# A change to a kernel

A Trainium2 kernel in Tile. Each change is traced through the code before it is run; then its result is given, and at the end why.

## The inputs

From the reference program:

~~~python
D_MODEL = 1024
BATCH = 1
SEQ = 512
DEPTH = 2
N_A_LAYERS = DEPTH // 2
N_B_LAYERS = DEPTH - N_A_LAYERS
N_DENSE_FFN = (DEPTH + 1) // 2
N_MOE_FFN = DEPTH // 2
S5_GROUP = 16
S5_GROUPS = D_MODEL // S5_GROUP
S5_STATE = 64
S5_DT_MIN = 1e-3
S5_DT_MAX = 1e-1
MLA_HEADS = 8
QK_NOPE = 128
QK_ROPE = 64
V_DIM = 128
Q_LORA = 256
KV_LORA = 128
ROPE_THETA = 10000.0
Q_BLOCK = 128
FFN_DIM = 2816
N_EXPERTS = 8
TOP_K = 2
EXPERT_DIM = 3584
ROUTE_BLOCK = 128
ALPHA = (2.0 * DEPTH) ** 0.25
BETA = (8.0 * DEPTH) ** -0.25
LN_EPS = 1e-5
RMS_EPS = 1e-6
kernel_name = 'yoco_s5_mla_moe_deepnorm'
~~~

The reference program's inputs, by name, type and shape:

~~~text
x: float32 [1, 512, 1024]
s5_lam_re: float32 [1, 64, 64]
s5_lam_im: float32 [1, 64, 64]
s5_log_step: float32 [1, 64]
s5_b_re: float32 [1, 64, 64, 16]
s5_b_im: float32 [1, 64, 64, 16]
s5_c_re: float32 [1, 64, 16, 64]
s5_c_im: float32 [1, 64, 16, 64]
s5_d: float32 [1, 1024]
s5_w_glu: float32 [1, 1024, 2048]
mla_q_w_a: float32 [1, 1024, 256]
mla_q_norm: float32 [1, 256]
mla_q_w_b: float32 [1, 256, 1536]
mla_o_w: float32 [1, 1024, 1024]
kv_w_a: float32 [1024, 192]
kv_norm: float32 [128]
kv_w_b: float32 [128, 2048]
ffn_w_in: float32 [1, 1024, 5632]
ffn_w_out: float32 [1, 2816, 1024]
moe_router: float32 [1, 1024, 8]
moe_w_in: float32 [1, 8, 1024, 7168]
moe_w_out: float32 [1, 8, 3584, 1024]
ln_g: float32 [2, 2, 1024]
ln_b: float32 [2, 2, 1024]
~~~

## The kernel

This version passes the check below. Parts that the changes do not touch are left out, as marked.

~~~python
import math
from contextlib import ExitStack
import concourse.bass as bass
import concourse.tile as tile
from concourse import mybir
F = mybir.dt.float32
R = mybir.dt.float32r
H = mybir.dt.float16
I32 = mybir.dt.int32
AF = mybir.ActivationFunctionType
OP = mybir.AluOpType
AX = mybir.AxisListType
D = 1024
KD = 8
SEQ = 512
TT = 4
G, NP, GC = 64, 64, 16
L = 8
NJ = SEQ // L
FFN = 2816
NF = FFN // 128
HEADS = 8
NE = 8
ED = 3584
# ... lines 25 to 32 stand in the diff
XS = 16.0
HS = 16.0
LNS = 608
RSQRT = 519526879.0
class Halves:
    def __init__(self, a, b):
        self.t = [a, b]
    def __getitem__(self, key):
        k = key[1]
        if isinstance(k, slice):
            return self.t[k.start // 4][(key[0], slice(k.start % 4, k.start % 4 + k.stop - k.start)) + key[2:]]
        return self.t[k // 4][(key[0], k % 4) + key[2:]]
class Stream:
# ... lines 46 to 49 left out
    def load(self, upto):
        while self.loaded < min(upto, len(self.chunks)):
# ... lines 52 to 58 left out
    def convert(self, upto, alloc=None, eng=None, scale=None):
        nc = self.k.nc
        eng = eng or nc.vector
        while self.split < min(upto, len(self.chunks)):
            i = self.split
            self.load(i + 1)
            n = max(c[2] for c in self.chunks[i])
            raw = self.raw.pop(i)[:, :n]
            if alloc:
                hi, lo = (t[:, :n] for t in alloc())
            else:
                w = self.k.wp.tile([128, 2, 2048], R, name="wf", tag="wf", bufs=2)
                hi, lo = w[:, 0, :n], w[:, 1, :n]
            parts = len(scale) if scale else 1
            for j in range(parts):
                c = slice(j * n // parts, (j + 1) * n // parts)
                if scale:
                    nc.scalar.activation(hi[:, c], raw[:, c], AF.Copy, scale=scale[j])
                    nc.vector.scalar_tensor_tensor(lo[:, c], raw[:, c], scale[j], hi[:, c].bitcast(F), op0=OP.mult,
                                                   op1=OP.subtract)
                else:
                    nc.scalar.activation(hi[:, c], raw[:, c], AF.Copy)
                    eng.tensor_sub(lo[:, c], raw[:, c], hi[:, c].bitcast(F))
            self.out[i] = (hi, lo)
            self.split += 1
    def get(self, i, ahead=True):
        self.convert(i + (2 if ahead else 1))
        self.load(i + 4)
        return self.out.pop(i)
class Kernel:
# ... lines 89 to 92 left out
    def pool(self, name, side, **kw):
        p = self.tc.alloc_tile_pool(name=name, bufs=1, side=side, **kw)
        self.pools.append(p)
        return p
    def close(self):
        for p in reversed(self.pools):
            if not p._released:
                p.release()
    def dump(self, name, ap):
        if name in self.dev.get("dump", {}):
            self.nc.sync.dma_start(self.dev["dump"][name], ap)
    def consts(self):
        nc = self.nc
        p = self.cp = self.pool("consts", "left")
        jp = p.tile([128, 128], I32, name="jp")
        nc.gpsimd.iota(jp, pattern=[[1, 128]], base=0, channel_multiplier=-1)
        self.ident = p.tile([128, 128], F, name="ident")
# ... lines 110 to 115 stand in the diff
        nc.vector.tensor_scalar(self.before, jp, 0.0, None, op0=OP.is_gt)
        self.ones = p.tile([128, 128], H, name="ones")
        nc.vector.memset(self.ones, 1.0)
        self.sm = self.pool("small", "left")
    def small(self, shape, name, dtype=F, bufs=4):
        return self.sm.tile(shape, dtype, name=name, tag=name, bufs=bufs)
    def rsqrt(self, v, n, mul, add):
        V = self.nc.vector
        h = self.small([128, 4], "rs_h")[:, :n]
        y = self.small([128, 4], "rs_y")[:, :n]
        t = self.small([128, 4], "rs_t")[:, :n]
        V.tensor_scalar(h, v, -0.5 * mul, -0.5 * add, op0=OP.mult, op1=OP.add)
        V.tensor_scalar(y.bitcast(I32), h.bitcast(I32), -0.5, RSQRT, op0=OP.mult, op1=OP.add)
        for _ in range(3):
# ... lines 130 to 136 left out
    def load_gb(self, layer, which):
        g = self.gbp.tile([128, 2, D], F, name="gb", tag="gb", bufs=1)
        for i, n in enumerate(("ln_g", "ln_b")):
            src = self.A[n][layer, which]
            self.nc.gpsimd.dma_start(g[:, i], bass.AP(tensor=src.tensor, offset=src.offset, ap=[[0, 128], [1, D]]))
        self.gb = g
        self.junk = self.gbp.tile([128, D], mybir.dt.bfloat16, name="junk", tag="junk", bufs=1)
    def ln(self, x, sums, cut=LNS):
        nc = self.nc
        V = nc.vector
        nm = self.small([128, 1], "ln_nm")
        if sums.shape[1] == 2:
            V.tensor_scalar(nm, sums[:, 0:1], sums[:, 1:2], -1.0 / D, op0=OP.add, op1=OP.mult)
        else:
            V.tensor_reduce(nm, sums, axis=AX.X, op=OP.add)
            V.tensor_scalar(nm, nm, -1.0 / D, None, op0=OP.mult)
        ss = self.small([128, 1], "ln_ss")
        nc.scalar.activation(self.junk, x, AF.Square, bias=nm, accum_out=ss)
        yield ss
        rs = self.rsqrt(ss, 1, 1.0 / D, 1e-5)
        nb = self.small([128, 1], "ln_nb")
        V.tensor_mul(nb, nm, rs)
        nc.scalar.activation(x, x, AF.Identity, scale=rs, bias=nb)
        yield
        g, b = self.gb[:, 0], self.gb[:, 1]
        for eng, c in ((V, slice(0, cut)), (nc.gpsimd, slice(cut, D))):
            eng.tensor_mul(x[:, c], x[:, c], g[:, c])
            eng.tensor_add(x[:, c], x[:, c], b[:, c])
        yield
    def bank(self, name="ps"):
        return self.ps.tile([128, 512], F, name=name, tag="ps", bufs=8)
    def transpose_tt(self, src, tt):
        nc = self.nc
        for hf in range(2):
# ... lines 171 to 174 left out
            pv = p.rearrange("p (k t) -> p k t", k=4)
# ... lines 176 to 178 left out
    def mm3(self, out, lh, ll, rh, rl, first, last, **kw):
        mm = self.nc.tensor.matmul
        mm(out, lh, rh, start=first, stop=False, **kw)
        mm(out, lh, rl, start=False, stop=False, **kw)
        mm(out, ll, rh, start=False, stop=last, **kw)
# ... lines 184 to 194 left out
    def glu_quarter(self, q, st, before=None):
        acc = [self.bank("glu") for _ in range(TT)]
# ... lines 197 to 205 left out
    def glu_last(self, st):
        ws = [st.get(6), st.get(7, False)]
        ln = []
        for tt in range(TT):
            acc = self.bank("glu")
# ... lines 211 to 223 left out
        first = [st.get(self.c_ffn, False)]
# ... lines 225 to 235 left out
        nc.vector.scalar_tensor_tensor(x, x, ALPHA, sg, op0=OP.mult, op1=OP.add, accum_out=self.lsum[:, tt, q:q + 1])
    def ffn_chunks(self):
        w = self.A["ffn_w_in"][0].rearrange("(k p) (v f) -> p k v f", p=128, v=2)
        c = []
        for f in range(NF):
            c.append([(w[:, :, v, f * 128:(f + 1) * 128], v * 1024, (v + 1) * 1024,
                       lambda d: d.rearrange("p (k f) -> p k f", k=KD)) for v in range(2)])
        w = self.A["ffn_w_out"][0].rearrange("(f p) d -> p f d", p=128)
        for f in range(0, NF, 2):
            c.append([(w[:, f:f + 2], 0, 2048, lambda d: d.rearrange("p (f d) -> p f d", f=2))])
        return c
    def ffn_in(self, st, first):
        for f in range(2):
            self.ffn_f(f, first[f], 0, 256)
            self.transpose_tt(self.X[:, 2 + f], 2 + f)
        for f in range(2):
            self.ffn_f(f, first[f], 256, 512)
        first.clear()
        for f in range(2, NF):
            self.ffn_f(f, st.get(self.c_ffn + f), 0, 512)
    def ffn_f(self, f, w, t0, t1):
        nc = self.nc
        wh, wl = w
        n = t1 - t0
        pg, pu = self.bank()[:, :n], self.bank()[:, :n]
        for v, p in enumerate((pg, pu)):
            for k in range(KD):
                c = slice(v * 1024 + k * 128, v * 1024 + (k + 1) * 128)
                self.mm3(p, wh[:, c], wl[:, c], self.xh[:, k, t0:t1], self.xl[:, k, t0:t1], k == 0, k == KD - 1)
        sg = self.tp.tile([128, 512], F, name="ffn_s", tag="ffn_s", bufs=2)[:, :n]
# ... lines 266 to 272 stand in the diff
        nc.vector.tensor_sub(hl, sg, hh.bitcast(F))
# ... lines 274 to 281 stand in the diff
        for c in range(nchunk - 2):
            w = st.get(self.c_ffn + NF + c)
            h = self.h.pop(c)
            for tt in range(TT):
                self.out_mms(acc[tt], h, tt, w, c == 0, False)
        w = [st.get(self.c_ffn + NF + c, c == nchunk - 2) for c in (nchunk - 2, nchunk - 1)]
        hs = [self.h.pop(c) for c in (nchunk - 2, nchunk - 1)]
        for tt in range(TT):
            for i in range(2):
                self.out_mms(acc[tt], hs[i], tt, w[i], False, i == 1)
            yield acc[tt]
    def out_mms(self, acc, a, tt, w, first, last):
        ts = slice(tt * 128, (tt + 1) * 128)
        for k in range(2):
            for hf in range(2):
                s = slice(k * D + hf * 512, k * D + (hf + 1) * 512)
                self.mm3(acc[hf], a[0][:, k, ts], a[1][:, k, ts], w[0][:, s], w[1][:, s], first and k == 0, last and k == 1)
    def residual(self, tt, acc):
        sums = self.small([128, 2], "res_s")
        for hf in range(2):
            x = self.X[:, tt, hf * 512:(hf + 1) * 512]
            self.nc.vector.scalar_tensor_tensor(x, x, ALPHA, acc[hf], op0=OP.mult, op1=OP.add,
                                                accum_out=sums[:, hf:hf + 1])
        return self.ln(self.X[:, tt], sums)
    def mla_chunks(self):
# ... lines 307 to 309 left out
        for kk in range(2):
            c.append([(wk[:, 4 * kk:4 * kk + 4], 0, 768, lambda d: d.rearrange("p (k n) -> p k n", k=4)),
                      (wq[:, 4 * kk:4 * kk + 4], 768, 1792, lambda d: d.rearrange("p (k n) -> p k n", k=4))])
        wb = self.A["mla_q_w_b"][0].rearrange("(k p) (h n) -> p k h n", p=128, n=192)
        c.append([(wb[:, k, :, 128:192], k * 512, (k + 1) * 512, lambda d: d.rearrange("p (h n) -> p h n", n=64))
                  for k in range(2)])
        c.append([(wb[:, k, :, 0:128], k * 1024, (k + 1) * 1024, lambda d: d.rearrange("p (h n) -> p h n", n=128))
                  for k in range(2)])
        w = self.A["kv_w_b"].rearrange("p (h v n) -> p h v n", h=HEADS, v=2)
        for v in range(2):
            c.append([(w[:, :, v], 0, 1024, lambda d: d.rearrange("p (h n) -> p h n", h=HEADS))])
        w = self.A["mla_o_w"][0].rearrange("(f p) d -> p f d", p=128)
        for f in range(0, HEADS, 2):
            c.append([(w[:, f:f + 2], 0, 2048, lambda d: d.rearrange("p (f d) -> p f d", f=2))])
        return c
    def mla_setup(self):
# ... lines 326 to 328 left out
        nc.sync.dma_start(self.cs, self.A["rope"].rearrange("(t p) v n -> p t v n", p=128))
        self.gq = mp.tile([128, 3], F, name="gq")
        q = self.A["mla_q_norm"]
        nc.sync.dma_start(self.gq[:, 0:2], bass.AP(tensor=q.tensor, offset=q.offset, ap=[[1, 128], [128, 2]]))
        kvn = self.A["kv_norm"]
        nc.sync.dma_start(self.gq[:, 2:3], bass.AP(tensor=kvn.tensor, offset=kvn.offset, ap=[[1, 128], [1, 1]]))
        nc.gpsimd.tensor_scalar(self.gq[:, 0:2], self.gq[:, 0:2], 1.0 / math.sqrt(192.0), None, op0=OP.mult)
# ... lines 336 to 342 stand in the diff
        p = self.bank()
        ts = slice(tt * 128, (tt + 1) * 128)
        for k in range(KD):
            for c0, c1, n, base in ((0, 192, 192, 0), (192, 448, 256, 768)):
                wh, wl = wa[k // 4]
                o = base + (k % 4) * n
                self.mm3(p[:, c0:c1], self.xh[:, k, ts], self.xl[:, k, ts], wh[:, o:o + n], wl[:, o:o + n],
                         k == 0 and c0 == 0, k == KD - 1, skip_group_check=True)
        b = tt % 2
        n4 = self.nt[:, b * 512:(b + 1) * 512]
        kr = self.nt[:, 1024 + b * 256:1024 + (b + 1) * 256].rearrange("p (i v n) -> p i v n", i=4, v=2)
        ss = self.small([128, 2], "ss")
        nc.scalar.activation(self.junk[:, :128], p[:, :128], AF.Square, scale=128.0 ** -0.5, accum_out=ss[:, 0:1])
        nc.scalar.activation(self.junk[:, :256], p[:, 192:448], AF.Square, scale=1.0 / 16.0, accum_out=ss[:, 1:2])
        nc.scalar.activation(kr[:, 0], p[:, 128:192].rearrange("p (v n) -> p v n", v=2), AF.Copy)
        rs = self.rsqrt(ss, 2, 1.0, 1e-6)
# ... lines 359 to 363 left out
        sw = bass.AP(tensor=k2.tensor, offset=k2.offset + 32, ap=[k2.ap[0], [-32, 2], [1, 32]])
# ... lines 365 to 370 left out
    def mla_a2(self, tt, n4):
# ... lines 372 to 376 left out
        pv = p.rearrange("p (k t) -> p k t", k=4)
        nc.scalar.activation(self.ch[:, :, ts], pv, AF.Copy)
        nc.vector.tensor_sub(self.cl[:, :, ts], pv, self.ch[:, :, ts].bitcast(F))
    def mla_rope_q(self, tt, w):
# ... lines 381 to 388 left out
        q4, t2 = (r[:, i * 512:(i + 1) * 512].rearrange("p (h v n) -> p h v n", h=HEADS, v=2) for i in range(2))
# ... lines 390 to 404 left out
        for hf in range(2):
# ... lines 406 to 414 left out
        for tt in range(TT):
# ... lines 416 to 465 left out
    def mla_pt(self, qb):
# ... lines 467 to 471 left out
        pv = p.rearrange("p (k t) -> p k t", k=4)[:, :qb + 1]
# ... lines 473 to 476 left out
    def mla_pv(self, h):
# ... lines 478 to 480 left out
        ph, pl = (t.rearrange("p (k t) -> p k t", k=4) for t in self.pt)
# ... lines 482 to 484 left out
        for kb in range(1, 4):
            s = slice(kb * 128, 512)
            self.mm3(p[:, s], vh[:, kb, hs], vl[:, kb, hs], ph[:, kb, s], pl[:, kb, s], False, False,
                     skip_group_check=True)
# ... lines 489 to 492 left out
    def mla(self, st):
        nc = self.nc
        c0 = self.c_mla
        X = self.X
        ln = []
        for tt, acc in enumerate(self.ffn_out(st)):
# ... lines 499 to 511 left out
        next(ln[3])
# ... lines 513 to 516 left out
        def a2(tt):
            self.mla_a2(tt, n4.pop(tt))
        a(0)
        self.transpose_tt(X[:, 2], 2)
        a(1)
        st.convert(c0 + 3, scale=[self.gq[:, k:k + 1] for k in range(2)])
        wr = st.out.pop(c0 + 2)
        a2(0)
        self.transpose_tt(X[:, 3], 3)
# ... lines 526 to 530 left out
        self.dump("x2", X)
        st.convert(c0 + 4, scale=[self.gq[:, k:k + 1] for k in range(2)])
        wq = st.out.pop(c0 + 3)
        a2(2)
        self.mla_rope_q(1, wr)
        self.mla_rope_t(0)
        a2(3)
        self.nt = None
        st.load(c0 + 6)
        def halves(low):
# ... lines 541 to 547 stand in the diff
        self.mla_rope_t(1)
        self.mla_rope_q(3, wr)
        del wr
        qk = self.mla_qk(0, wq, wk)
        self.mla_rope_t(2)
        self.xh.t[1] = self.xl.t[1] = None
        self.v = {}
        self.mla_v(0, [self.big.tile([128, 2048], R, name="v0", tag="r8", bufs=6) for _ in range(2)], wv)
        self.mla_v(1, [self.slot("v1") for _ in range(2)], wv)
        del wv
        self.mla_rope_t(3)
        self.rq = None
        self.pt = [self.slot("pt", low=True) for _ in range(2)]
        ep = self.pool("softmax", "left")
        self.e = [ep.tile([128, (qb + 1) * 128], F, name=f"e{qb}") for qb in range(TT)]
        st.load(c0 + 8)
        soft = []
        for h in range(HEADS + 1):
            if h == HEADS:
                wq = wk = qk = self.qa = self.ch = self.cl = None
            for qb in range(TT):
                if h:
                    low = self.mla_pt(qb)
                soft = [m for m in soft if next(m)]
                if h:
                    low()
                if h < HEADS:
                    soft.append(self.mla_soft(qb, self.mla_scores(h, qb, qk)))
                    next(soft[-1])
# ... lines 577 to 580 left out
                self.s5_xt(1)
            if h:
                self.mla_pv(h - 1)
            if h == 1:
                st.convert(c0 + 7)
                st.load(c0 + 9)
            if h == HEADS - 2:
                wq = wk = None
# ... lines 589 to 595 stand in the diff
        wo = [st.out.pop(c0 + 6 + i) for i in range(4)]
        self.route_setup()
        self.lg = None
        for tt in range(TT):
            if tt == 2:
                self.route_tt(0)
            if tt == 3:
                self.route_tt(1)
            acc = [self.bank() for _ in range(2)]
            for c in range(4):
                self.out_mms(acc, (self.xh[:, 2 * c:2 * c + 2], self.xl[:, 2 * c:2 * c + 2]), tt, wo[c], c == 0, c == 3)
            for _ in self.residual(tt, acc):
                pass
        wo.clear()
        self.route_tt(2)
        self.route_tt(3)
        self.dump("x3", X)
    def route_setup(self):
        nc = self.nc
        self.wr = self.mp.tile([128, KD, NE], F, name="wr")
        nc.sync.dma_start(self.wr, self.A["moe_router"][0].rearrange("(k p) e -> p k e", p=128))
        self.xfh, self.xfl = (self.slot(n, H, low=True).rearrange("p (t d) -> p t d", t=TT) for n in ("xfh", "xfl"))
        self.x3t = self.slot("x3t", F).rearrange("p (b k t) -> p b k t", b=2, k=KD)
    def route_tt(self, tt):
        nc = self.nc
        if self.lg is None:
            self.lg = self.bank("lg")
        lg = self.lg
        x = self.X[:, tt]
        xt = self.x3t[:, tt % 2]
        for hf in range(2):
# ... lines 627 to 630 left out
            pv = p.rearrange("p (k t) -> p k t", k=4)
# ... lines 632 to 639 left out
    def route(self, lg):
        nc = self.nc
        p = self.rp
        V = nc.vector
        bc = lambda a, s: a.to_broadcast(s)
# ... lines 645 to 651 left out
        s3 = [128, TT, NE]
        def t3(name):
            return p.tile(s3, F, name=name)
        def t2(name, n=TT):
            return p.tile([128, n], F, name=name)
# ... lines 657 to 662 left out
        m, oh = [], []
# ... lines 664 to 683 left out
        for tt in range(TT):
# ... lines 685 to 694 left out
        V.scalar_tensor_tensor(key, cnt, 8.0, ev, op0=OP.mult, op1=OP.subtract)
# ... lines 696 to 698 left out
        V.tensor_reduce(rk, gt, axis=AX.X, op=OP.add)
        rh = p.tile(s88, F, name="rh")
# ... lines 701 to 704 left out
        V.tensor_reduce(ordf, tmp, axis=AX.X, op=OP.add)
# ... lines 706 to 709 left out
        V.tensor_copy(pos, pp[:, :TT * NE].rearrange("p (t e) -> p t e", t=TT))
        V.scalar_tensor_tensor(pm, pos, 1.0, M, op0=OP.add, op1=OP.mult)
        self.pr = p.tile([128, TT, NE], F, name="pr")
        s4 = [128, NE, NE]
        for tt in range(TT):
            t4 = p.tile(s4, F, name="t4", tag="t4", bufs=2)
            V.tensor_mul(t4, rh, bc(pm[:, tt, None, :], s4))
            V.tensor_reduce(self.pr[:, tt], t4, axis=AX.X, op=OP.add)
        def late():
            tmp2 = p.tile(s88, F, name="tmp88b")
            V.tensor_mul(tmp2, rh, bc(cnt[:, None, :], s88))
            cr = t2("cr", NE)
            V.tensor_reduce(cr, tmp2, axis=AX.X, op=OP.add)
            V.tensor_tensor(cr, cr, self.capb[:, 0], op=OP.is_gt)
            self.over = t2("over", 1)
            V.tensor_reduce(self.over, cr, axis=AX.X, op=OP.add)
            V.tensor_mul(tmp2, rh, bc(self.capb[:, 1, :, None], s88))
            be = t2("be", NE)
            V.tensor_reduce(be, tmp2.rearrange("p r e -> p e r"), axis=AX.X, op=OP.add)
            row = t3("row")
            V.tensor_tensor(row, pos, bc(be[:, None, :], s3), op=OP.add)
            V.tensor_scalar(row, row, float(SLOTS - 1), None, op0=OP.min)
            d = t2("gd")
            V.tensor_sub(d, m[1], m[0])
            e = t2("ge")
            nc.scalar.activation(e, d, AF.Exp)
            g = [t2("g0"), t2("g1")]
# ... lines 737 to 749 stand in the diff
            self.G = t3("Gd")
# ... lines 751 to 789 stand in the diff
                nc.sync.dma_start(t.rearrange("p (k f) -> p k f", k=KD),
                                  wi[:, bass.ds(e, 1), :, part, c * CH:(c + 1) * CH].rearrange("p o k f -> p (o k) f"))
            else:
                nc.sync.dma_start(t.rearrange("p (f d) -> p f d", d=D),
                                  wo[:, bass.ds(e, 1), 2 * c:2 * c + 2].rearrange("p o f d -> p (o f) d"))
            self.mraw[i, part] = t
            self.nload += 1
    def moe_conv(self, i, part):
        nc = self.nc
        if i >= NE * NCH:
            return
        raw = self.mraw.pop((i, part))
        if part == 0:
            w = self.wp.tile([128, 2, 2, KD * CH], H, name="wi", tag="wf", bufs=2)
            w = [w[:, 0], w[:, 1]]
            w += [self.op.tile([128, 2 * D], H, name=n, tag=n, bufs=3) for n in ("woh", "wol")]
            self.mw[i] = w
        wih, wil, woh, wol = self.mw[i]
        hi, lo = (wih[:, part], wil[:, part]) if part < 2 else (woh, wol)
        nc.scalar.activation(hi, raw, AF.Copy, scale=WS)
        self.mlo.append((3 * i + part, lo, raw, hi))
    def moe_lo(self):
        if self.mlo:
            n, lo, raw, hi = self.mlo.pop(0)
            self.nc.vector.scalar_tensor_tensor(lo, raw, WS, hi, op0=OP.mult, op1=OP.subtract)
# ... lines 815 to 821 stand in the diff
        p = self.gbank()
        for v in range(2):
            for k in range(KD):
                s = slice(k * CH + ft * 128, k * CH + (ft + 1) * 128)
                self.mm3(p[:, v * cap:(v + 1) * cap], wih[:, v, s], wil[:, v, s], xh[:, k], xl[:, k],
                         k == 0, k == KD - 1)
        sg = self.hp.tile([128, max(CAPS)], F, name="hs", tag="hs", bufs=3)[:, :cap]
        h = self.hp.tile([128, max(CAPS)], F, name="hf", tag="hf", bufs=3)[:, :cap]
        nc.scalar.activation(sg, p[:, :cap], AF.Silu, scale=1.0 / (WS * XS))
        nc.vector.scalar_tensor_tensor(h, p[:, cap:2 * cap], HS / (WS * XS), sg, op0=OP.mult, op1=OP.mult)
        hh = self.hp.tile([128, max(CAPS)], H, name="hh", tag="hh", bufs=5)[:, :cap]
        hl = self.hp.tile([128, max(CAPS)], H, name="hl", tag="hl", bufs=5)[:, :cap]
        nc.vector.tensor_copy(hh, h)
# ... lines 835 to 860 stand in the diff
        cap = CAPS[r]
        ys = self.ys.pop(r)
        for s0 in range(0, cap, 128):
            n = min(128, cap - s0)
            yr = self.hp.tile([128, D], F, name="yr", tag="yr", bufs=2)
            for hf in range(2):
                p = self.gbank()
                for i in range(4):
                    b, o = divmod(hf * 4 + i, 3)
                    nc.tensor.transpose(p[:n, i * 128:(i + 1) * 128], ys[:, b, o * cap + s0:o * cap + s0 + n], self.ident)
# ... lines 871 to 893 stand in the diff
                self.moe_lo()
# ... lines 895 to 943 stand in the diff
        V = nc.vector
        reg = nc.values_load(flag[0:1, 0:1], min_val=0, max_val=1,
                             skip_runtime_bounds_check_because="the result of a comparison")
        with tc.If(reg > 0):
            p = self.pool("general", "right")
            ps = self.pool("general_ps", None, space=bass.MemoryType.PSUM)
            xt = p.tile([128, KD, 512], F, name="gxt")
            acc = p.tile([128, TT, D], F, name="gacc")
            for tt in range(TT):
                for k in range(KD):
                    b = ps.tile([128, 512], F, name="gp", tag="gp", bufs=6)
                    nc.tensor.transpose(b[:, :128], self.X[:, tt, k * 128:(k + 1) * 128], self.ident)
                    V.tensor_copy(xt[:, k, tt * 128:(tt + 1) * 128], b[:, :128])
                V.tensor_scalar(acc[:, tt], self.X[:, tt], ALPHA, None, op0=OP.mult)
            for e in range(NE):
                wi = self.A["moe_w_in"][0, e].rearrange("(k p) (v f) -> p k v f", p=128, v=2)
                wo = self.A["moe_w_out"][0, e].rearrange("(f p) d -> p f d", p=128)
                with tc.For_i(0, ED // 128, 1) as f:
                    w = p.tile([128, KD, 2, 128], F, name="gw", tag="gw", bufs=1)
                    for v in range(2):
                        nc.sync.dma_start(w[:, :, v], wi[:, :, v, bass.ds(f * 128, 128)])
                    w2 = p.tile([128, D], F, name="gw2", tag="gw2", bufs=1)
                    nc.sync.dma_start(w2, wo[:, bass.ds(f, 1)].rearrange("p o d -> p (o d)"))
                    b = [ps.tile([128, 512], F, name="gp", tag="gp", bufs=6) for _ in range(2)]
                    for v in range(2):
                        for k in range(KD):
                            nc.tensor.matmul(b[v], w[:, k, v], xt[:, k], start=k == 0, stop=k == KD - 1)
# ... lines 971 to 980 left out
            for tt in range(TT):
                sums = self.small([128, 1], "fin_s")
# ... lines 983 to 987 left out
    def s5_loads(self):
        nc = self.nc
        A = self.A
# ... lines 991 to 1017 left out
    def s5_tile(self, name, shape=(128, 32), dtype=F):
        return self.r2.tile(list(shape), dtype, name="s5_" + name)
    def s5_params(self):
        nc = self.nc
        V = nc.vector
# ... lines 1023 to 1058 left out
        nc.scalar.activation(sh, th, AF.Sin, scale=0.5)
# ... lines 1060 to 1152 left out
        return bass.AP(tensor=x.tensor, offset=x.offset + x.ap[1][0], ap=[x.ap[0], [-x.ap[1][0], 2]] + list(x.ap[2:]))
# ... lines 1154 to 1172 left out
    def s5_a(self, eng, h):
        A = self.wp.tile([128, 2, 16, L * GC], F, name="s5_A", tag="wf", bufs=2)
        at = lambda t0, t1: A[:, :, :, t0 * GC:t1 * GC]
# ... lines 1176 to 1182 left out
    def s5_in(self, h, A, E):
        nc = self.nc
        V = nc.vector
        S = self.S
        V.memset(S[:, :, h * 16:h * 16 + 16, 0:1], 0.0)
        def trans(b, hh):
            p = self.bank()
            at = self.r3.tile([128, 2, 2, 128], F, name="s5_at", tag="s5_at", bufs=2)
# ... lines 1191 to 1197 left out
        for b in range(4):
            q = self.bank()
            for hh in range(2):
                at = nxt
                if 2 * b + hh < 7:
                    nxt = trans(b + hh, 1 - hh)
                for i in range(2):
                    g = (h * 16 + b * 4 + hh * 2 + i) * 2
                    for part in range(2):
                        o = ((hh * 2 + i) * 2 + part) * 64
                        for par in range(2):
                            rows = slice(par * 64, par * 64 + 64)
# ... lines 1210 to 1215 left out
        V = self.nc.vector
# ... lines 1217 to 1221 left out
        for part in range(2):
# ... lines 1223 to 1225 left out
        V = self.nc.vector
        hs = slice(h * 16, h * 16 + 16)
        dec = self.dec[:, hs].rearrange("p g j -> p (g j)")
        for part in range(2):
# ... lines 1230 to 1234 left out
    def s5_c(self):
        nc = self.nc
        for part in range(2):
            for hf in range(2):
# ... lines 1239 to 1242 left out
                pv = p.rearrange("p (k g r c) -> p (k g) r c", k=4, g=4, r=2)
                for par in range(2):
                    rows = slice(par * 64, par * 64 + 64)
                    nc.scalar.activation(self.O[rows, part, hf * 16:hf * 16 + 16, 0:GC], pv[rows, :, par], AF.Copy,
                                         scale=-1.0 if part else 1.0)
# ... lines 1248 to 1253 left out
        V = self.nc.vector
# ... lines 1255 to 1267 left out
    def s5_k(self, h):
# ... lines 1269 to 1273 left out
        for par in range(2):
            rows = slice(par * 64, par * 64 + 64)
# ... lines 1276 to 1278 left out
        for v in range(2):
            b = self.bank()
            for k in range(4):
# ... lines 1282 to 1285 left out
                own, late = ([[self.bz[:, part * 1024 + pr * 64 + sh:part * 1024 + pr * 64 + sh + 64]
# ... lines 1287 to 1289 left out
                mm(b[:, k * 128:k * 128 + 2 * GC], self.ident, self.dd[:, v, h * 4 + k], start=False, stop=False,
                   skip_group_check=True)
# ... lines 1292 to 1303 left out
    def s5_y(self, dp):
# ... lines 1305 to 1308 left out
        halves = [slice(par * 64, par * 64 + 64) for par in range(2)]
# ... lines 1310 to 1328 left out
    def s5_act(self, dp):
        nc = self.nc
        y = self.ydt.pop(dp)
        for t0 in (0, 4):
# ... lines 1333 to 1335 left out
            pv = p.rearrange("p (t r j) -> p r t j", t=4, r=2)
# ... lines 1337 to 1340 left out
    def run(self):
# ... lines 1342 to 1345 left out
        self.Y = dram.tile([SLOTS, D], F, name="Y")
# ... lines 1347 to 1349 left out
        if phases != "moe":
# ... lines 1351 to 1377 left out
            st = Stream(self, self.glu_chunks() + self.ffn_chunks() + self.mla_chunks())
# ... lines 1379 to 1396 left out
            self.X = self.pool("x", "left").tile([128, TT, D], F, name="X")
# ... lines 1398 to 1412 left out
            self.sp = self.pool("s8", "right")
            self.h = {}
            for q in range(1, 3):
                self.glu_quarter(q, st)
            self.ffn_in(st, self.glu_last(st))
            self.dump("x1", self.X)
            self.load_gb(0, 1)
            self.mla(st)
            del st
            self.x3t = None
            self.sp.release()
        else:
            self.X = self.pool("x", "left").tile([128, TT, D], F, name="X")
            self.gbp = self.pool("gb", "left")
            self.mp = self.pool("mla", "left")
            self.sl = self.pool("s8_low", "right")
            self.sp = self.pool("s8", "right")
            nc.gpsimd.dma_start(self.X, self.A["x3"].rearrange("(t p) d -> p t d", p=128))
# ... lines 1431 to 1433 left out
                self.route_tt(tt)
            self.x3t = None
            self.sp.release()
        if phases == "dense":
            return self.close()
        self.rp = self.pool("route", "left")
        late = self.route(self.lg)
        self.load_gb(1, 1)
# ... lines 1442 to 1460 stand in the diff
        self.close()
def body(tc, A, out, dev=None):
    with tc.manual_schedule():
        Kernel(tc, A, out, dev).run()
_INS = ['x', 's5_lam_re', 's5_lam_im', 's5_log_step', 's5_b_re', 's5_b_im', 's5_c_re', 's5_c_im',
        's5_d', 's5_w_glu', 'mla_q_w_a', 'mla_q_norm', 'mla_q_w_b', 'mla_o_w', 'kv_w_a', 'kv_norm', 'kv_w_b',
        'ffn_w_in', 'ffn_w_out', 'moe_router', 'moe_w_in', 'moe_w_out', 'ln_g', 'ln_b']
_OUTS = [((1, 512, 1024), 'float32')]
def rope_table():
    import numpy as np
    inv = np.float32(10000.0) ** (-np.arange(0, 64, 2, dtype=np.float32) / np.float32(64))
    ang = np.arange(SEQ, dtype=np.float32)[:, None] * inv[None, :]
    return np.stack([np.cos(ang), -np.sin(ang), np.sin(ang)], axis=1).astype(np.float32)
def kernel(**inputs):
# ... lines 1475 to 1480 left out
    aps = {n: nc.dram_tensor(f"in_{n}_dram", a.shape, mybir.dt.from_np(a.dtype), kind="ExternalInput").ap()
           for n, a in arrays.items()}
    outs = [nc.dram_tensor(f"out_{i}_dram", s, mybir.dt.from_np(_np.dtype(d)), kind="ExternalOutput").ap()
            for i, (s, d) in enumerate(_OUTS)]
# ... lines 1485 to 1488 left out
~~~

## The check

Each version is built for the chip and then run in the instruction-level simulator with its race detector on. The run must end, and the outputs must be finite and agree with the reference within bounds. A version can fail by a data race, a semaphore race, a deadlock, NaN or inf, wrong values, a read of memory that it has not written, or a refusal by the build. The simulator fills memory that was never written with NaN and refuses most reads of bytes that still belong to an earlier tile. Tile gives a tile its slot at its first write; tiles of one tag take their slots in the order in which the code first writes them, while other ready work may be reordered; a deadlock over slots is found when the kernel is built.

## Change 1, to the kernel above

~~~diff
--- before.py
+++ after.py
@@ -25,8 +25,13 @@
 CH = 256
 NCH = ED // CH
 CAPS = (168, 152, 144, 136, 132, 128, 124, 120)
-BASES = tuple(sum(CAPS[:r]) for r in range(NE))
-SLOTS = sum(CAPS)
+PLAN = ((4,), (0, 7), (1, 6), (2,), (3,), (5,))
+DUE = ((0, 7), (1, 6), (2, 3), (), (5,), ())
+RANKS = [r for ph in PLAN for r in ph]
+LAST = RANKS[-1]
+BASES = {r: sum(CAPS[q] for q in RANKS[:i]) for i, r in enumerate(RANKS)} | {LAST: 0}
+SLOTS = sum(CAPS) - CAPS[LAST]
+MOE = [(r, c) for ph in PLAN for c in range(NCH) for r in ph]
 ALPHA = math.sqrt(2.0)
 NEG = -1.0e30
 WS = 1024.0
@@ -110,6 +115,8 @@
         nc.vector.tensor_scalar(self.ident, jp, 0.0, None, op0=OP.is_equal)
         self.identr = p.tile([128, 128], R, name="identr")
         nc.vector.tensor_scalar(self.identr, jp, 0.0, None, op0=OP.is_equal)
+        self.identh = p.tile([128, 128], H, name="identh")
+        nc.vector.tensor_scalar(self.identh, jp, 0.0, None, op0=OP.is_equal)
         self.maskr = p.tile([128, 128], R, name="maskr")
         nc.vector.tensor_scalar(self.maskr, jp, 0.0, NEG, op0=OP.is_gt, op1=OP.mult)
         self.before = p.tile([128, 128], H, name="before")
@@ -266,7 +273,7 @@
         nc.scalar.activation(sg, pg, AF.Silu)
         nc.vector.tensor_mul(sg, pu, sg)
         if f // 2 not in self.h:
-            h = self.slot("ffh", low=f // 2 >= 8).rearrange("p (a f t) -> p a f t", a=2, f=2)
+            h = self.slot("ffh", low=f // 2 >= 9).rearrange("p (a f t) -> p a f t", a=2, f=2)
             self.h[f // 2] = (h[:, 0], h[:, 1])
         hh, hl = (h[:, f % 2, t0:t1] for h in self.h[f // 2])
         nc.scalar.activation(hh, sg, AF.Copy)
@@ -274,8 +281,8 @@
     def slot(self, name, dtype=R, low=False):
         shape = [128, 4096 if dtype == H else 2048]
         if low:
-            return self.sl.tile(shape, dtype, name=name, tag="s8", bufs=3)
-        return self.sp.tile(shape, dtype, name=name, tag="s8", bufs=8)
+            return self.sl.tile(shape, dtype, name=name, tag="s8", bufs=2)
+        return self.sp.tile(shape, dtype, name=name, tag="s8", bufs=9)
     def ffn_out(self, st):
         nchunk = NF // 2
         acc = [[self.bank() for _ in range(2)] for _ in range(TT)]
@@ -336,7 +343,7 @@
         view = lambda t: t.rearrange("p (k t) -> p k t", k=4)
         self.ch, self.cl = view(self.slot("ch")), view(self.slot("cl"))
         self.qa = [view(self.slot("qa")) for _ in range(2)]
-        self.nt = self.slot("nt", F, low=True)
+        self.nt = self.slot("nt", F)
         self.rq = [self.slot("rq", F, low=True) for _ in range(2)]
     def mla_a(self, tt, wa):
         nc = self.nc
@@ -541,7 +548,7 @@
             t = self.slot("wkv", low=low)
             return t[:, :1024], t[:, 1024:]
         skv = [self.gq[:, 2:3]]
-        st.convert(c0 + 5, alloc=lambda: halves(True), scale=skv)
+        st.convert(c0 + 5, alloc=lambda: halves(False), scale=skv)
         st.convert(c0 + 6, alloc=lambda: halves(False), scale=skv)
         wk, wv = st.out.pop(c0 + 4), st.out.pop(c0 + 5)
         self.mla_rope_q(2, wr)
@@ -589,7 +596,7 @@
                 st.convert(c0 + 8)
                 st.load(c0 + 10)
             if h == HEADS - 1:
-                st.convert(c0 + 9, alloc=lambda: (self.slot("wo"), self.slot("wo", low=True)))
+                st.convert(c0 + 9, alloc=lambda: (self.slot("wo"), self.slot("wo")))
         st.convert(c0 + 10, alloc=lambda: (self.slot("wo"), self.slot("wo")))
         self.v = self.pt = None
         ep.release()
@@ -737,13 +744,22 @@
             V.tensor_scalar(g[1], e, 1.0, None, op0=OP.add)
             V.reciprocal(g[0], g[1])
             V.tensor_mul(g[1], e, g[0])
-            self.gate = g
+            self.gate = []
             self.rows = []
             t = t3("trow")
             rf = t2("rf")
+            own = t2("own")
+            rl = bc(rh[:, LAST, None, :], s3)
             for i in range(2):
+                V.tensor_mul(t, oh[i], rl)
+                V.tensor_reduce(own, t, axis=AX.X, op=OP.add)
+                V.tensor_scalar(own, own, -1.0, 1.0, op0=OP.mult, op1=OP.add)
+                gi = t2(f"gi{i}")
+                V.tensor_mul(gi, g[i], own)
+                self.gate.append(gi)
                 V.tensor_mul(t, oh[i], row)
                 V.tensor_reduce(rf, t, axis=AX.X, op=OP.add)
+                V.tensor_mul(rf, rf, own)
                 ri = p.tile([128, TT], I32, name=f"ri{i}")
                 V.tensor_copy(ri, rf)
                 self.rows.append(ri)
@@ -751,39 +767,52 @@
             V.tensor_mul(self.G, oh[0], bc(g[0][:, :, None], s3))
             V.tensor_mul(t, oh[1], bc(g[1][:, :, None], s3))
             V.tensor_add(self.G, self.G, t)
+            V.tensor_mul(t, self.G, rl)
+            self.glast = t2("glast")
+            V.tensor_reduce(self.glast, t, axis=AX.X, op=OP.add)
         return late
-    def dispatch(self, r):
+    def dispatch(self, r, share=False):
         nc = self.nc
         cap = CAPS[r]
-        sel = self.dp.tile([128, TT, max(CAPS)], H, name="sel", tag="sel", bufs=2)
+        sel = self.hp.tile([128, TT, max(CAPS)], H, name="sel", tag="sel", bufs=2)
         for tt in range(TT):
             nc.vector.tensor_scalar(sel[:, tt, :cap], self.iof[:, 1:cap + 1], self.pr[:, tt, r:r + 1], None,
                                     op0=OP.is_equal)
-        out = []
+        t = self.xep.tile([128, 2 * KD * max(CAPS)], H, name="xe", tag="xe", bufs=4)[:, :2 * KD * cap]
+        t = t.rearrange("p (a k s) -> p a k s", a=2, k=KD)
+        n = min(512 // cap, 4)
         for part, x in enumerate((self.xfh, self.xfl)):
-            xe = self.xep.tile([128, KD, cap], H, name=f"xe{r}{part}")
-            for b, (k0, k1) in enumerate(((0, 3), (3, 6), (6, 8))):
+            for k0 in range(0, KD, n):
+                k1 = min(k0 + n, KD)
                 p = self.gbank()
                 for k in range(k0, k1):
                     for tt in range(TT):
                         nc.tensor.matmul(p[:, (k - k0) * cap:(k - k0 + 1) * cap], x[:, tt, k * 128:(k + 1) * 128],
                                          sel[:, tt, :cap], start=tt == 0, stop=tt == TT - 1)
                 pv = p[:, :(k1 - k0) * cap].rearrange("p (k s) -> p k s", s=cap)
-                if (b + part) % 2:
-                    nc.vector.tensor_copy(xe[:, k0:k1], pv)
+                if share and (part + k0 // n) % 2:
+                    nc.vector.tensor_copy(t[:, part, k0:k1], pv)
                 else:
-                    nc.scalar.activation(xe[:, k0:k1], pv, AF.Copy)
-            out.append(xe)
-        self.xe[r] = out
+                    nc.scalar.activation(t[:, part, k0:k1], pv, AF.Copy)
+                if k1 == KD and part:
+                    self.xe[r] = (t[:, 0], t[:, 1])
+                yield
+        if r == LAST:
+            p = self.gbank()
+            for tt in range(TT):
+                nc.tensor.matmul(p[:cap, tt * 128:(tt + 1) * 128], sel[:, tt, :cap], self.identh, start=True, stop=True)
+            self.selt = self.hp.tile([128, 512], R, name="selt")
+            nc.scalar.activation(self.selt[:cap], p[:cap], AF.Copy)
+            yield
     def gbank(self):
-        return self.pg.tile([128, 512], F, name="gu", tag="gu", bufs=5)
+        return self.pg.tile([128, 512], F, name="gu", tag="gu", bufs=3)
     def moe_load(self, upto):
         nc = self.nc
         wi = self.A["moe_w_in"][0].rearrange("e (k p) (v f) -> p e k v f", p=128, v=2)
         wo = self.A["moe_w_out"][0].rearrange("e (f p) d -> p e f d", p=128)
         while self.nload < min(upto, 3 * NE * NCH):
             i, part = divmod(self.nload, 3)
-            r, c = divmod(i, NCH)
+            r, c = MOE[i]
             e = self.ereg[r]
             t = self.big.tile([128, 2048], F, name="mraw", tag="r8", bufs=6)
             if part < 2:
@@ -815,7 +844,7 @@
             self.moe_load(n + 7)
     def moe_in(self, i, ft):
         nc = self.nc
-        r, c = divmod(i, NCH)
+        r, c = MOE[i]
         cap = CAPS[r]
         wih, wil = self.mw[i][:2]
         xh, xl = self.xe[r]
@@ -835,26 +864,41 @@
         nc.vector.tensor_sub(hl, h, hh)
         self.mh[i, ft] = (hh, hl)
     def moe_out(self, i):
-        r, c = divmod(i, NCH)
+        r, c = MOE[i]
         cap = CAPS[r]
         woh, wol = self.mw.pop(i)[2:]
+        direct = cap <= 128
         if c == 0:
-            self.y = self.py.tile([128, 3, 512], F, name="y", tag="y", bufs=1)
+            n = 2 if direct else 3
+            self.y[r] = self.py.tile([128, n, 512], F, name=f"y{n}", tag=f"y{n}", bufs=1)
+        y = self.y[r]
         for ft in range(2):
             hh, hl = self.mh.pop((i, ft))
+            first, last = c == 0 and ft == 0, c == NCH - 1 and ft == 1
+            if direct:
+                for hf in range(2):
+                    s = slice(ft * D + hf * 512, ft * D + (hf + 1) * 512)
+                    self.mm3(y[:cap, hf], hh, hl, woh[:, s], wol[:, s], first, last)
+                continue
             for dt in range(KD):
                 b, o = divmod(dt, 3)
                 s = slice(ft * D + dt * 128, ft * D + (dt + 1) * 128)
-                first = c == 0 and ft == 0 and o == 0
-                self.mm3(self.y[:, b, o * cap:(o + 1) * cap], woh[:, s], wol[:, s], hh, hl,
-                         first, c == NCH - 1 and ft == 1, skip_group_check=True)
+                self.mm3(y[:, b, o * cap:(o + 1) * cap], woh[:, s], wol[:, s], hh, hl, first and o == 0, last,
+                         skip_group_check=True)
     def moe_y(self, r):
         nc = self.nc
         cap = CAPS[r]
+        y = self.y.pop(r)
+        if cap <= 128:
+            yr = self.hp.tile([128, D], F, name="yr", tag="yr", bufs=2)
+            for hf in range(2):
+                nc.scalar.activation(yr[:cap, hf * 512:(hf + 1) * 512], y[:cap, hf], AF.Copy, scale=1.0 / (WS * HS))
+            nc.gpsimd.dma_start(self.Y[BASES[r]:BASES[r] + cap], yr[:cap])
+            return
         ys = self.hp.tile([128, 3, 512], F, name="ys", tag="ys", bufs=1)
         for b in range(3):
             n = (2 if b == 2 else 3) * cap
-            nc.scalar.activation(ys[:, b, :n], self.y[:, b, :n], AF.Copy, scale=1.0 / (WS * HS))
+            nc.scalar.activation(ys[:, b, :n], y[:, b, :n], AF.Copy, scale=1.0 / (WS * HS))
         self.ys[r] = ys
     def moe_rows(self, r):
         nc = self.nc
@@ -871,23 +915,63 @@
                 nc.scalar.activation(yr[:n, hf * 512:(hf + 1) * 512], p[:n], AF.Copy)
             row = BASES[r] + s0
             nc.gpsimd.dma_start(self.Y[row:row + n], yr[:n])
-    def moe(self):
-        tot = NE * NCH
-        self.mraw, self.mw, self.mh, self.ys, self.mlo = {}, {}, {}, {}, []
+    def moe_sum(self):
+        nc = self.nc
+        self.acc = [self.slot("acc", F, low=True).rearrange("p (t d) -> p t d", t=2) for _ in range(2)]
+        self.acc = [a[:, t] for a in self.acc for t in range(2)]
+        for tt in range(TT):
+            nc.gpsimd.tensor_scalar(self.acc[tt], self.X[:, tt], ALPHA, None, op0=OP.mult)
+        yield
+        yg = []
+        def add():
+            tt, i, y = yg.pop(0)
+            nc.vector.scalar_tensor_tensor(self.acc[tt], y, self.gate[i][:, tt:tt + 1], self.acc[tt], op0=OP.mult,
+                                           op1=OP.add)
+        for tt in range(TT):
+            for i in range(2):
+                if len(yg) == 2:
+                    add()
+                    yield
+                y = self.hp.tile([128, D], F, name="yr", tag="yr", bufs=2)
+                nc.gpsimd.indirect_dma_start(out=y, out_offset=None, in_=self.Y,
+                                             in_offset=bass.IndirectOffsetOnAxis(ap=self.rows[i][:, tt:tt + 1], axis=0))
+                yg.append((tt, i, y))
+        for _ in range(2):
+            yield
+            add()
+        yield
+    def moe(self, late):
+        tot = len(MOE)
+        self.mraw, self.mw, self.mh, self.ys, self.mlo, self.y = {}, {}, {}, {}, [], {}
         self.nload = 0
         self.moe_load(6)
-        for r in range(NE):
-            self.dispatch(r)
-            if r == 3:
-                for part in range(3):
-                    self.moe_conv(0, part)
-                    self.moe_lo()
-                self.moe_conv(1, 0)
-        self.xfh = self.xfl = None
-        self.dp.release()
-        self.sl.release()
-        self.hp = self.pool("moe_h", "right")
-        pending = None
+        for r in PLAN[0]:
+            for _ in self.dispatch(r, True):
+                pass
+        for part in range(3):
+            self.moe_conv(0, part)
+            self.moe_lo()
+        self.moe_conv(1, 0)
+        late()
+        work = [[g for r in due for g in [self.dispatch(r)]] for due in DUE]
+        work[-1].append(self.moe_sum())
+        pieces = [sum(2 * -(-KD // min(512 // CAPS[r], 4)) + (r == LAST) for r in due) for due in DUE]
+        pieces[-1] = 10
+        phase = [p for p, ph in enumerate(PLAN) for _ in range(NCH * len(ph))]
+        steps = [2 * (NCH * len(ph) - 1) for ph in PLAN]
+        done = [0] * len(PLAN)
+        at = [0] * len(PLAN)
+        def fill(i):
+            p = phase[min(i, tot - 1)]
+            at[p] += 1
+            while work[p] and done[p] * steps[p] < pieces[p] * at[p]:
+                done[p] += 1
+                if next(work[p][0], True) is True:
+                    work[p].pop(0)
+                    done[p] -= 1
+            if p == len(DUE) - 2 and not any(work[:-1]):
+                self.xfh = self.xfl = None
+        pending = []
         for i in range(tot + 1):
             if i < tot:
                 self.moe_conv(i + 1, 1)
@@ -895,49 +979,68 @@
                 self.moe_in(i, 0)
                 self.moe_conv(i + 1, 2)
                 self.moe_lo()
+                fill(i)
                 self.moe_in(i, 1)
                 self.moe_conv(i + 2, 0)
                 self.moe_lo()
-            if pending is not None:
-                self.moe_rows(pending)
-                pending = None
+                if MOE[i][1] == NCH - 1:
+                    del self.xe[MOE[i][0]]
+            if pending:
+                self.moe_rows(pending.pop(0))
+            if i < tot:
+                fill(i)
             if i > 0:
                 self.moe_out(i - 1)
-                if i % NCH == 0:
-                    self.moe_y(i // NCH - 1)
-                    pending = i // NCH - 1
-        self.moe_rows(pending)
+                r, c = MOE[i - 1]
+                if c == NCH - 1 and r != LAST:
+                    self.moe_y(r)
+                    if r in self.ys:
+                        pending.append(r)
+        for w in work:
+            for g in w:
+                list(g)
     def finish(self):
         nc = self.nc
         V = nc.vector
-        p = self.fp = self.pool("finish", "right")
+        p = self.hp
+        cap = CAPS[LAST]
         bad = p.tile([128, TT + 1], H, name="bad")
         V.tensor_copy(bad[:, TT:], self.over)
-        ys = {}
-        for tt in range(TT):
-            for i in range(2):
-                y = p.tile([128, D], F, name="yg", tag="yg", bufs=8)
-                nc.gpsimd.indirect_dma_start(out=y, out_offset=None, in_=self.Y,
-                                             in_offset=bass.IndirectOffsetOnAxis(ap=self.rows[i][:, tt:tt + 1], axis=0))
-                ys[tt, i] = y
-        for tt in range(TT):
-            r = p.tile([128, D], F, name="fr", tag="fr", bufs=2)
-            V.tensor_scalar(r, self.X[:, tt], ALPHA, None, op0=OP.mult)
-            sums = self.small([128, 1], "fin_s")
-            V.scalar_tensor_tensor(r, ys[tt, 0], self.gate[0][:, tt:tt + 1], r, op0=OP.mult, op1=OP.add)
-            V.scalar_tensor_tensor(r, ys[tt, 1], self.gate[1][:, tt:tt + 1], r, op0=OP.mult, op1=OP.add, accum_out=sums)
-            ss, *_ = self.ln(r, sums)
-            nc.sync.dma_start(self.out[0, tt * 128:(tt + 1) * 128], r)
+        y = self.y.pop(LAST)
+        yh, yl = (p.tile([128, D], R, name=n, tag="yr", bufs=2).rearrange("p (v d) -> p v d", v=2) for n in ("yh", "yl"))
+        for hf in range(2):
+            nc.scalar.activation(yh[:cap, hf], y[:cap, hf], AF.Copy, scale=1.0 / (WS * HS))
+            V.scalar_tensor_tensor(yl[:cap, hf], y[:cap, hf], 1.0 / (WS * HS), yh[:cap, hf].bitcast(F), op0=OP.mult,
+                                   op1=OP.subtract)
+        ln = []
+        def end(tt):
+            ss, gen = ln[tt]
+            next(gen)
+            next(gen)
+            nc.sync.dma_start(self.out[0, tt * 128:(tt + 1) * 128], self.acc[tt])
             ok = self.small([128, 1], "ok")
             V.tensor_scalar(ok, ss, 3.0e38, None, op0=OP.is_lt)
             V.tensor_scalar(bad[:, tt:tt + 1], ok, -1.0, 1.0, op0=OP.mult, op1=OP.add)
+        for tt in range(TT):
+            sums = self.small([128, 2], "res_s")
+            for hf in range(2):
+                b = self.gbank()
+                for i, part in enumerate((yh, yl)):
+                    nc.tensor.matmul(b, self.selt[:cap, tt * 128:(tt + 1) * 128], part[:cap, hf], start=i == 0, stop=i == 1)
+                a = self.acc[tt][:, hf * 512:(hf + 1) * 512]
+                V.scalar_tensor_tensor(a, b, self.glast[:, tt:tt + 1], a, op0=OP.mult, op1=OP.add,
+                                       accum_out=sums[:, hf:hf + 1])
+            gen = self.ln(self.acc[tt], sums)
+            ln.append((next(gen), gen))
+            if tt:
+                end(tt - 1)
+        end(TT - 1)
         ps = self.gbank()
         nc.tensor.matmul(ps[:, :TT + 1], self.ones, bad, start=True, stop=True)
         nb = p.tile([128, 1], F, name="nb")
         V.tensor_reduce(nb, ps[:, :TT + 1], axis=AX.X, op=OP.add)
         flag = self.rp.tile([128, 1], I32, name="flag")
         V.tensor_scalar(flag, nb, 0.0, None, op0=OP.is_gt)
-        p.release()
         return flag
     def general(self, flag):
         nc, tc = self.nc, self.tc
@@ -1442,19 +1545,20 @@
         self.ereg = [nc.values_load(self.order[0:1, r:r + 1], engines=[mybir.EngineType.SP], min_val=0, max_val=NE - 1,
                                     skip_runtime_bounds_check_because="a sum of at most one index under 8")
                      for r in range(NE)]
-        late()
         psA.release()
-        self.dp = self.pool("dispatch", "right")
+        self.hp = self.pool("moe_h", "right")
         self.pg = self.pool("psG", None, space=bass.MemoryType.PSUM)
         self.py = self.pool("psY", None, space=bass.MemoryType.PSUM)
         self.xep = self.pool("xe", "left")
         self.xe = {}
         self.op = self.pool("moe_out", "left")
-        self.moe()
+        self.moe(late)
+        flag = self.finish()
+        self.acc = None
         self.hp.release()
+        self.sl.release()
         self.op.release()
         self.xep.release()
-        flag = self.finish()
         self.py.release()
         self.pg.release()
         self.general(flag)
~~~

### Trace

1. The diff, in order.
 - Constants: `PLAN`, `DUE`, `RANKS`, `LAST`, a `BASES` dict, smaller `SLOTS`, `MOE` order.
 - `identh`: new [128,128] H tile in consts.
 - `slot`: tag "s8", low pool 3 to 2 slots, high pool 8 to 9; `ffh`, `nt`, `wkv`, `wo` shift to match.
 - `late`: gates scaled by `own`, rows of `LAST` set to 0, `glast`.
 - `dispatch`: now a generator, tag "xe" with 4 slots, "sel" in `hp`, `selt` for `LAST`; "gu" 5 to 3 banks.
 - `moe_out`/`moe_y`: direct [token, d] accumulation in "y2" for cap <= 128, "y3" otherwise.
 - `moe_sum`: gathers from `Y` inside the MoE loop, tag "yr".
 - `moe`: `work`, `pieces`, `fill`; `finish`: last rank added by matmul; pool order in `run`.

2. Constants by hand. `RANKS` = 4,0,7,1,6,2,3,5, so `LAST` = 5. Caps sum to 1104; `SLOTS` = 1104-128 = 976. `BASES`: 4→0, 0→132, 7→300, 1→420, 6→572, 2→696, 3→840, and 5→0. Rank 3 ends at 840+136 = 976, exactly `SLOTS`. Indexing `BASES[r]` works on a dict; the lines that build `capb` are left out.

3. Low and high slots. Low takes `ffh` chunks 9 and 10, then two `rq`, two `pt`, then `xfh`/`xfl`: two at a time, and `self.rq = None` precedes `pt`, `self.v = self.pt = None` precedes `route_setup`. High takes `ffh` 0 to 8, nine slots. Later `ch`, `cl`, two `qa` and `nt` take five; `self.nt = None` stands before `halves`, then two `wkv` make six, `qk` seven and two `v1` nine. At h = 7, with `wk` dropped at h = 6, the two `wo` fit. No wait on an unfreed slot appears in the printed lines.

4. PSUM. "gu" 3 banks, "y2" 2, "y3" 3: eight banks, each [128,512] F being 2 KiB. Does any phase need two "y3" at once? Phases are (4), (0,7), (1,6), (2), (3), (5); caps 168,152,144,136,132 go to y3 and 128,124,120 to y2, at most one of each per phase. `moe_y` pops the old tile before the next rank's `c == 0`. For y3, 3*168 = 504 columns fit. Its `first and o == 0` sets the start flag only once per bank, as the Trainium skill's PSUM page asks for groups sharing a zero region. In direct mode each half has its own bank. Closed.

5. `dispatch`. n = 512//cap is 3 for caps 132 to 168, so groups (0,3),(3,6),(6,8); 4 for the rest. "xe" live counts: phase 0 holds 4,0,7; phase 1 holds 0,7,1,6; phase 2 holds 1,6,2,3. Each is at most four, and `del self.xe[...]` follows the last `moe_in`. `selt` for cap 128 fills all 128 rows before `finish` reads it; its operands `sel` and `identh` are both H. Fine.

6. Does `fill` finish each dispatch in time? Phase 0: pieces 6+4 = 10, steps = 2*(14-1) = 26. At at = 26 the loop runs until done = 10, and `self.xe[r]` is set before the last yield. That is the second `fill` of i = 12, before `moe_in(14, 0)`. Phase 4: pieces 4+1 = 5; at at = 27 the generator ends and `self.xfh = self.xfl = None` runs; the last reads of `xfh` and `xfl`, in that dispatch, are written before `moe_sum` wants the low slots for `acc`. Closed.

7. `late()` now runs after the first dispatch; its `rows` and `gate` are read only in phase 5. `own` is 1 - membership in rank 5, so such a token gets row 0 and gate 0; row 0 belongs to rank 4 and is written after phase 0. Multiplying a finite row by 0 is harmless.

8. Are all `Y` rows written before `moe_sum` gathers? The last rank stored in `Y` is 3, whose 14 chunks are i = 84 to 97. Phase 5 is i = 98 to 111. At i = 98 the body is `moe_in(98,0)`, `fill(98)`, `moe_in(98,1)`, an empty `pending`, `fill(98)`, then `moe_out(97)` with c = 13, so `moe_y(3)`. Cap 136 > 128, so only `ys` is written and rank 3 is appended to `pending`; no row of `Y` has been stored.

9. Now i = 99. The order is `moe_in(99,0)`, `fill(99)`, `moe_in(99,1)`, and only then `self.moe_rows(pending.pop(0))`. What does that first `fill(99)` run? pieces[-1] = 10, steps = 26. At at = 1: 0*26 < 10, so one piece (the `ALPHA` scaling, done = 1); then 26 < 10 fails. At at = 2: 26 < 20 fails. At at = 3, the first `fill(99)`: 26 < 30 holds. The generator resumes after its first yield, issues the gathers for (tt 0, i 0) and (tt 0, i 1), then at (1, 0) finds `len(yg) == 2` and calls `add()`. So both gathers of tt 0 are written ahead of `nc.gpsimd.dma_start(self.Y[row:row + n], yr[:n])` for rank 3.

10. Could Tile reorder this back? It follows dependencies in written order: a gather reading `Y` before a write to `Y` becomes a write-after-read, so the rank 3 stores wait for the gathers. Rows 840 to 975 have no earlier writer: every other rank ends at 840 and nothing else printed writes `Y`. Both DMAs are also issued from gpsimd in that order.

11. Which tokens are touched? `rows` for tt 0 holds 128 tokens times two choices; rank 3 is a middle expert by load, roughly an eighth of 256 choices, about 30. For each, the gather returns memory that was never written, which the simulator fills with NaN. `add()` would multiply it by a nonzero gate and add it to `acc[0]`, so acc, the sums and the layer norm would turn NaN.

12. Does the rescue close it? `ok` compares `ss` with 3.0e38, so NaN would set `bad` and take `general`, which recomputes the result from `self.X`. The NaN would nevertheless already be in what the gather reads.

13. The remaining places. In `finish`, `yh`/`yl` take the "yr" tag at 4096 bytes like the others, and the gathers were consumed by the last `add()`. `acc` lives in `sl`, released after `finish`. `general` is the only reader of `self.X` after that and `self.X` is intact.

14. Weighing. Slots, banks and generator pacing hold up. The order of step 9 is fixed by arithmetic on every schedule: two gathers read rank 3's rows before they exist. NaN on the way into `acc` is expected; a report as an unwritten read is the nearest alternative.

Verdict before the run: it produces NaN or inf (chance of passing: 5 in 100).

### Result

The version produced NaN or inf.

~~~text
NonfiniteError: Y_79 has 12288 nan elements, 9.375% of the runs that the gather moves
~~~

## Trying a fix

Step 9 holds: at i = 99 `fill(99)` gathers before `moe_rows(3)` stores rows 840 to 975. The 12288 nan elements are 12 rows of 1024, 9.375% of the 128 gathered. The stores must precede that `fill`; hoisting them also keeps the pacing.

~~~diff
--- before.py
+++ after.py
@@ -980,4 +980,6 @@
                 self.moe_conv(i + 1, 2)
                 self.moe_lo()
+                if pending:
+                    self.moe_rows(pending.pop(0))
                 fill(i)
                 self.moe_in(i, 1)
@@ -986,6 +988,4 @@
                 if MOE[i][1] == NCH - 1:
                     del self.xe[MOE[i][0]]
-            if pending:
-                self.moe_rows(pending.pop(0))
             if i < tot:
                 fill(i)
~~~

At i = 98 the two calls of `fill` run only the scaling piece, since 26 < 20 fails. At i = 99 the rank 3 stores now come first, so every gather follows all stores into `Y`. Every pending rank is still drained within i < tot. The two `yr` tiles of `moe_rows` come before the gathers' tiles, so two slots suffice. The remaining risk is a second fault in the new `finish`, which the NaN may have hidden. Chance of passing: 86 in 100.

The patched version passed the check.

The run confirms that storing rank 3 before the first `fill(99)` removes the NaN; the patched version was not run on a chip. The patch cures the fault and keeps the pieces and their pacing. It moves `moe_rows` of every pending rank ahead of a `fill` and `moe_in(i, 1)`. It still rests on at = 2 issuing no gather at i = 98: `pieces[-1]` of 14 would, since 26 < 28. One more `yield` in `moe_sum` before its first gather is another place for the repair (not run): the first `fill(99)` would then end at that `yield`, and 52 < 10 * at first holds at at = 6, in i = 100.

## Why change 1 failed

A read of `Y` must be written after the stores that fill it, because Tile takes its dependencies from written order: a store written later only waits for the gather. Before the change, every gather stood in `finish`, after the loop and its last `self.moe_rows(pending)`.

A chip would be harmed (not run): the gather takes whatever the DRAM held. Stale values of ordinary size pass `is_lt` 3.0e38 and give wrong output; only those that make `ss` NaN or at least 3.0e38 would set `bad` and reach `general`.

The trace in hindsight. Step 9 decided it, with step 8; both recount correctly, as do the `BASES` of step 2 and the pacing of step 6. Step 11's "about 30" covers two gathers of 128 (an eighth of 256 is 32); the message's count concerns one. The result settles the doubt left in step 14: the report came as NaN in the gather. Step 10 leaned on Tile keeping the written order, which both results bear out. The pass of the patched version also bears out steps 3 to 5, 7 and 13 as far as the check reaches: no second fault showed behind the NaN. Step 2 noted that the `capb` lines are left out, and step 13 touches `general`, which is partly left out; neither bears on the fault.

To carry over. When background work is paced by a counter inside a loop, compute the trip at which each piece is issued, and compare it with the trip, and the place within the trip, at which the last producer of its data is stored, including any store deferred to the next trip.
